# A change to a kernel

A Trainium2 kernel in Tile. Each change is traced through the code before it is run; then its result is given, and at the end why.

## The inputs

From the reference program:

~~~python
D_MODEL = 1024
BATCH = 1
SEQ = 512
DEPTH = 1
CHUNK = 64
N_META = 16
PAD_FRONT = CHUNK - N_META
SSD_EXPAND = 2
SSD_INNER = SSD_EXPAND * D_MODEL
SSD_HEAD_DIM = 64
SSD_HEADS = SSD_INNER // SSD_HEAD_DIM
SSD_GROUPS = 8
SSD_HPG = SSD_HEADS // SSD_GROUPS
SSD_STATE = 128
SSD_CONV = 4
SSD_GN = SSD_GROUPS * SSD_STATE
SSD_XBC = SSD_INNER + 2 * SSD_GN
POOL_WIDTH = D_MODEL
POOL_WINDOWS = (2, 4, 8, 16)
POOL_GROUPS = len(POOL_WINDOWS)
POOL_GROUP_DIM = POOL_WIDTH // POOL_GROUPS
N_BRANCH = 2
COL_Z = 0
COL_XBC = COL_Z + SSD_INNER
COL_DT = COL_XBC + SSD_XBC
COL_POOL = COL_DT + SSD_HEADS
COL_GATE = COL_POOL + POOL_WIDTH
IN_COLS = COL_GATE + N_BRANCH * D_MODEL
N_EXPERTS = 16
N_EXPERT_GROUPS = 4
EXPERTS_PER_GROUP = N_EXPERTS // N_EXPERT_GROUPS
TOP_K = 2
D_EXPERT = 512
DN_ALPHA = (2.0 * DEPTH) ** 0.25
DN_BETA = (8.0 * DEPTH) ** -0.25
LN_EPS = 1e-5
RMS_EPS = 1e-5
kernel_name = "hybrid_ssd_pool_moe_deepnorm"
~~~

The reference program's inputs, by name, type and shape:

~~~text
x: float32 [1, 512, 1024]
meta_tokens: float32 [16, 1024]
ln_in_g: float32 [1024]
ln_in_b: float32 [1024]
w_router: float32 [1024, 16]
w_in: float32 [1, 1024, 9248]
conv_w: float32 [1, 4, 4096]
conv_b: float32 [1, 4096]
dt_bias: float32 [1, 32]
a_log: float32 [1, 32]
d_skip: float32 [1, 32]
ssd_norm_w: float32 [1, 2048]
w_ssd_out: float32 [1, 2048, 1024]
w_pool: float32 [1, 4, 256, 256]
pool_scale: float32 [1, 1024]
b_gate: float32 [1, 2048]
w_out: float32 [1, 1024, 1024]
ln1_g: float32 [1, 1024]
ln1_b: float32 [1, 1024]
w_exp_gate: float32 [1, 16, 1024, 512]
w_exp_up: float32 [1, 16, 1024, 512]
w_exp_down: float32 [1, 16, 512, 1024]
ln2_g: float32 [1, 1024]
ln2_b: float32 [1, 1024]
~~~

## The kernel

This version passes the check below. Parts that the changes do not touch are left out, as marked.

~~~python
import itertools
import math
from contextlib import ExitStack
import concourse.bass as bass
import concourse.tile as tile
from concourse import mybir
from concourse._compat import with_exitstack
from concourse.masks import make_identity
F32 = mybir.dt.float32
F32R = mybir.dt.float32r
BF = mybir.dt.bfloat16
I32 = mybir.dt.int32
U32 = mybir.dt.uint32
AF = mybir.ActivationFunctionType
OP = mybir.AluOpType
AX = mybir.AxisListType
ENG = mybir.EngineType
D = 1024
NM = 16
S = 512
L = NM + S
HF = L // 2
KT = D // 128
INNER = 2048
GN = 1024
HEADS = 32
GROUPS = 8
COL_X = INNER
COL_B = COL_X + INNER
COL_C = COL_B + GN
COL_DT = COL_C + GN
COL_POOL = COL_DT + HEADS
COL_GATE = COL_POOL + D
NE = 16
DE = 512
ALPHA = 2.0 ** 0.25
LN_EPS = 1e-5
EPS2 = LN_EPS / ALPHA ** 2
RMS_EPS = 1e-5
NT = S // 128
NX = 10
CAP = 96
BK = 32
PW = 768
RP = 2
RX = 5
RZ = 2
RMW = 208
FX = 1
ZS = 0
HP1 = 1000
HP2 = -100
EXN = (2,3)
W1 = 0
GX = 1
AT = ((), ((6,0),(8,0),(14,0)), ((6,1),(8,1),(12,0),(14,1),(20,0)), ((6,2),(8,2),(12,1),(14,2),(20,1)))
LASTS = (3,3,"0",3,"1",2,"2",2,3,"3",3)
HFB = 4
SPL = (5,)
MXP = [(0,0),(0,1),(1,0),(1,1)]
QV = 0
# ... lines 62 to 64 left out
POOLED = {5:[(0,0),(0,1),(1,0),(1,1)],6:[(t,i) for t in range(4) for i in range(2)]}
MA = []
MS = [(0,0),(1,0)]
PX = 2
SG = 1
EV = (0, 3, 2)
NPRE = 4
FAR = 65536
SEED = float(0x5F3759DF) - 2.0 ** 22 - 2.0 ** 31
class InOrder:
    def __init__(self, tc, eng):
        self.tc, self.eng = tc, eng
    def __getattr__(self, name):
        f = getattr(self.eng, name)
        return lambda *a, **k: self.tc.keep_in_program_order(f(*a, **k))
@with_exitstack
def hybrid_kernel(ctx, tc, x, meta_tokens, ln_in_g, ln_in_b, w_router, w_in, conv_w, conv_b,
# ... lines 82 to 84 left out
    V, A, G, T, Q = nc.vector, nc.scalar, nc.gpsimd, nc.tensor, nc.sync
# ... lines 86 to 88 left out
    def flat(v):
        return v.rearrange("o c -> (o c)") if len(v.shape) == 2 else v
    def bcast_row(v, n):
        return bass.AP(tensor=v.tensor, offset=v.offset, ap=[[0, 128], [1, n]])
    consts = ctx.enter_context(tc.tile_pool(name="consts", bufs=1))
    dram = ctx.enter_context(tc.tile_pool(name="dram", bufs=1, space=bass.MemoryType.DRAM))
    rawp = ctx.enter_context(tc.tile_pool(name="raw", bufs=RP))
    ga = ctx.enter_context(tc.tile_pool(name="ga", bufs=1))
    h_dram = dram.tile([S, D], F32, name="h_dram")
    aD = dram.tile([HEADS, S], F32, name="aD")
    eD = dram.tile([HEADS, S], F32, name="eD")
    cD = dram.tile([HEADS, NT], F32, name="cD")
    h1_dram = dram.tile([S, D], F32, name="h1_dram")
    s_dram = dram.tile([4, 128, 2, S], F32, name="s_dram")
    o_dram = dram.tile([S, D], F32, name="o_dram")
    ident = consts.tile([128, 128], F32, name="ident")
    make_identity(nc, ident)
    mask = consts.tile([128, 128], F32, name="mask")
# ... lines 107 to 109 left out
    ones = consts.tile([128, 128], F32, name="ones")
    G.memset(ones, 1.0)
    onesb = consts.tile([128, 128], BF, name="onesb")
    G.memset(onesb, 1.0)
    tri = consts.tile([128, 128], BF, name="tri")
# ... lines 115 to 117 left out
    iota_r = consts.tile([128, 128], F32, name="iota_r")
    G.iota(iota_r, pattern=[[1, 128]], base=0, channel_multiplier=0, **exact)
    tokc = consts.tile([128, NT], F32, name="tokc")
    G.iota(tokc, pattern=[[128, NT]], base=-FAR, channel_multiplier=1, **exact)
    tokf = consts.tile([128, NT], F32, name="tokf")
    G.iota(tokf, pattern=[[128, NT]], base=0, channel_multiplier=1, **exact)
    rev4 = consts.tile([128, 4], F32, name="rev4")
    G.iota(rev4, pattern=[[-1, 4]], base=4, channel_multiplier=0, **exact)
    ohs = consts.tile([128, NT, NE], BF, name="ohs")
    oha = consts.tile([128, NT, 2, NE], F32, name="oha")
    rank = consts.tile([128, NT, 2], F32, name="rank")
    wts = consts.tile([128, NT, 2], F32, name="wts")
    sx = consts.tile([128, NT, 2], F32, name="sx")
    few = consts.tile([128, 8], F32, name="few")
    jc, epsc, epsq, ixl = (few[:, i:i + 1] for i in range(4))
    ixl = ixl.bitcast(I32)
    G.memset(jc, 0.0)
    G.memset(epsc, EPS2)
# ... lines 136 to 138 left out
    idx = consts.tile([128, NE], I32, name="idx")
    wsl = consts.tile([128, NE], F32, name="wsl")
    ixq = [consts.tile([128, NE], I32, name=f"ixq{i}") for i in range(2)]
    wq = [consts.tile([128, NE], F32, name=f"wq{i}") for i in range(2)]
    rest = consts.tile([128, NT], I32, name="rest")
    etab = consts.tile([1, 1 + NX], I32, name="etab")
    cols = consts.tile([128, 128], F32, name="cols")
    wrg = consts.tile([128, KT, NE], F32, name="wrg")
    sbB = consts.tile([128, 2 * NE], F32, name="sbB")
# ... lines 148 to 150 left out
    def col(c):
        return cols[:, c:c + 1]
    def rsqrt_steps(r, u, hv, src, scale, eps):
        yield V.tensor_scalar(hv, src, 0.5 * scale, 0.5 * eps, op0=OP.mult, op1=OP.add)
        yield V.tensor_scalar(r.bitcast(I32), hv.bitcast(I32), -0.5, SEED, op0=OP.mult, op1=OP.add)
        for _ in range(3):
            if r.shape[1] == 1:
# ... lines 158 to 165 left out
    def run(steps):
        for _ in steps:
            pass
    def weave(*steps):
        steps = list(steps)
        while steps:
            steps = [s_ for s_ in steps if next(s_, None) is not None]
    def ln_stats(pool, v, rows=128, e=LN_EPS):
        st = pool.tile([128, 2, 6], F32, name="st", tag="st", bufs=2)
        for i in range(2):
            V.bn_stats(st[:rows, i, :], v[:rows, i * 512:(i + 1) * 512])
        return ln_scale(pool, st, rows, e)
    def ln_scale(pool, st, rows=128, e=LN_EPS, between=None):
        mv = pool.tile([128, 8], F32, name="mv", tag="mv", bufs=2)
        mean, var, r, u, nb, hv = (mv[:rows, i:i + 1] for i in range(6))
        V.bn_aggr(mv[:rows, 0:2], st[:rows])
        if between:
            between(mean)
        run(rsqrt_steps(r, u, hv, var, 1.0, e))
        V.scalar_tensor_tensor(nb, mean, -1.0, r, op0=OP.mult, op1=OP.mult)
        return mean, r, nb
    hpool = ctx.enter_context(tc.tile_pool(name="hpool", bufs=1, side="right"))
    wsp = ctx.enter_context(tc.tile_pool(name="wsp", bufs=3, side="right"))
    nsp = [2]
    third = [True, True]
    def rows2(E, r, src, r0):
        n = r.shape[1] * 128
        E.dma_start(r.rearrange("p (q j) c -> p q (j c)", j=2),
                    src[r0:r0 + n, :].rearrange("(q p j) c -> p q (j c)", p=128, j=2))
    def cols2(v, k):
        c0 = k // 2 * 256 + k % 2
        return v[:, c0:c0 + 255:2]
    def halves(shape):
        nsp[0] += 1
        return [wsp.tile(list(shape), F32R, name=n, tag=n + "3" if o and nsp[0] % 3 == 0 else n,
                         bufs=1 if o and nsp[0] % 3 == 0 else 2) for n, o in zip(("wh", "wl"), third)]
    def split(src, n=1, E=None, copies=None):
        wh, wl = halves(src.shape)
        split_to(wh, wl, src, n, E, copies)
        return wh, wl
    def split_to(wh, wl, src, n=1, E=None, copies=None):
        m = src.shape[1] // n
        for i in range(n):
            c = slice(i * m, (i + 1) * m)
            if copies is None:
                A.copy(wh[:, c], src[:, c])
            elif i == 0:
                A.copy(wh, src)
            (E[i] if E else V).tensor_sub(wl[:, c], src[:, c], wh[:, c])
    with ExitStack() as p1:
        hH = hpool.tile([128, KT, L], F32R, name="hH")
        hL = [hpool.tile([128, n, L], F32R, name=f"hL{u}") for u, n in enumerate((4, 2, 2))]
        hH, hL = [hH[:, k, :] for k in range(KT)], [t[:, k, :] for t, n in zip(hL, (4, 2, 2)) for k in range(n)]
        cwc = hpool.tile([128, 128], F32, name="cwc")
        psB = p1.enter_context(tc.tile_pool(name="psB", bufs=4, space=bass.MemoryType.PSUM))
        psA_s = p1.enter_context(ExitStack())
        psA = psA_s.enter_context(tc.tile_pool(name="psA", bufs=2, space=bass.MemoryType.PSUM))
        grp_s = p1.enter_context(ExitStack())
        grp = grp_s.enter_context(tc.tile_pool(name="grp", bufs=2))
        pre = []
        for i in range(NPRE):
            t = grp.tile([128, L + 3], F32, name=f"pre{i}", bufs=1)
            G.memset(t[:, 0:3], 0.0)
            pre.append(t)
        rms = [grp.tile([128, RMW], F32, name=f"rm{i}", bufs=1) for i in range(2)]
        def pair(name):
            return grp.tile([128, 2, L], F32, name=name)
        def mm():
            return psA.tile([128, 2, 512], F32, name="mm", tag="mm")
        def ss(shape=(128, 512)):
            return psB.tile(list(shape), F32, name="ss", tag="ss")
        def load_win(c0, n):
            t = rawp.tile([128, KT, n], F32, name="raw", tag="raw")
            Q.dma_start(t, w_in[:, c0:c0 + n].rearrange("(k p) c -> p k c", p=128))
            return t
        def proj(ps, wh, wl, j=0):
            n = 0
            cs = slice(j * 128, (j + 1) * 128)
            for k in range(KT):
                for w, h in ((wh, hH), (wh, hL), (wl, hH)):
                    for i in range(2):
                        T.matmul(ps[:, i, :HF], lhsT=w[:, k, cs], rhs=h[k][:, i * HF:(i + 1) * HF],
                                 start=(n == 0), stop=(n == 3 * KT - 1))
                    n += 1
        def proj_half(ps, wh, wl, j, i):
            cs = slice(j * 128, (j + 1) * 128)
            n = 0
            for k in range(KT):
                for w, h in ((wh, hH), (wh, hL), (wl, hH)):
                    T.matmul(ps[:, i, :HF], lhsT=w[:, k, cs], rhs=h[k][:, i * HF:(i + 1) * HF],
                             start=(n == 0), stop=(n == 3 * KT - 1))
                    n += 1
        def proj512(ps, wh, wl, j=0):
            n = 0
            cs = slice(j * 128, (j + 1) * 128)
            for k in range(KT):
                for w, h in ((wh, hH), (wh, hL), (wl, hH)):
                    T.matmul(ps, lhsT=w[:, k, cs], rhs=h[k][:, NM:],
                             start=(n == 0), stop=(n == 3 * KT - 1))
                    n += 1
        npre = [0]
        def conv(ps, ct, o):
            p = pre[npre[0] % NPRE]
            npre[0] += 1
            A.copy(p[:, 3:].rearrange("p (i c) -> p i c", i=2), ps[:, :, :HF])
            V.tensor_scalar(o, p[:, 0:L], cwc[:, ct:ct + 1], None, op0=OP.mult)
            for k in range(1, 4):
                V.scalar_tensor_tensor(o, p[:, k:k + L], cwc[:, 32 * k + ct:32 * k + ct + 1], o,
                                       op0=OP.mult, op1=OP.add)
            A.activation(o, o, AF.Silu, bias=col(C_CB + ct))
            return o
        st, yst, yend = {}, {}, {}
        def g_x(g):
            MARK(f"x{g}")
            wh, wl = split(load_win(COL_X + g * 256, 256))
            xs = pair("x")
            for j in range(2):
                ps = mm()
                proj(ps, wh, wl, j)
                conv(ps, 2 * g + j, xs[:, j, :])
            st[g] = [[xs[:, j, :] for j in range(2)]]
        def g_bc(g):
            MARK(f"bc{g}")
            r = rawp.tile([128, KT, 256], F32, name="raw", tag="raw")
# ... lines 290 to 313 left out
        hd = hd_s.enter_context(tc.tile_pool(name="head", bufs=1, side="right"))
        def hbig(tag, bufs):
            return hd.tile([128, D if tag == "xt" else L], F32, name=tag, tag=tag, bufs=bufs)
        xt = [hbig("xt", NT) for _ in range(NT)]
        xm = hd.tile([NM, D], F32, name="xm")
        wdt = hd.tile([128, KT, HEADS], F32, name="wdt")
        packG = hd.tile([16, 128], F32, name="packG")
# ... lines 321 to 327 left out
        packA = hd.tile([128, 128], F32, name="packA")
        packB = hd.tile([128, 128], F32, name="packB")
        G.memset(packA, 0.0)
        def rows(v, r0, n):
            Q.dma_start(packA[r0:r0 + n, :], flat(v).rearrange("(t p) -> t p", p=128))
# ... lines 333 to 342 left out
        dsr = hd.tile([128, 2], F32, name="dsr")
# ... lines 344 to 346 left out
        def evac_h(dst, src, k, n):
            f = hbig("hf", HFB)[:, :n]
            h = hH[k][:, dst:dst + n]
            if k % 4 < EV[0]:
                A.activation(f, src, AF.Identity, bias=col(C_B + k), scale=col(C_G + k))
            else:
                V.tensor_scalar(f, src, col(C_G + k), col(C_B + k), op0=OP.mult, op1=OP.add)
            last_[A] = A.copy(h, f).ins
            E = G if k % 4 < EV[1] else V
            last_[E] = E.tensor_sub(hL[k][:, dst:dst + n], f, h).ins
            return 1
        ab = [hd.tile([128, n, 2], F32, name=f"ab{n}") for n in (3, 2)]
        rq = [hd.tile([128, 4, n], F32, name=f"rq{n}") for n in (3, 2)]
        G.memset(ab[0], 0.0)
        sums_ = hd.tile([128, 2], F32, name="sums_")
        def stats(v, n, o):
            s_ = hd.tile([128, 2, 6], F32, name="st", tag="st", bufs=3)
            for h in range(2):
                V.bn_stats(s_[:n, h, :], v[:n, h * 512:(h + 1) * 512])
            V.bn_aggr(o[:n], s_[:n])
        def chain(i, scale):
            yield from rsqrt_steps(rq[i][:, 0], rq[i][:, 1], rq[i][:, 2], ab[i][:, :, 1], scale, LN_EPS)
        def norm(v, n, i, c):
            V.tensor_scalar(v[:n], v[:n], ab[i][:n, c, 0:1], rq[i][:n, 0, c:c + 1],
                            op0=OP.subtract, op1=OP.mult)
        plain = V, A, G
        V, A, G = (InOrder(tc, e_) for e_ in plain)
        wdr = rawp.tile([128, KT, 4, HEADS], F32, name="raw", tag="raw")
# ... lines 375 to 386 left out
        for t in (2, 3):
            a_ = ab[1][:, t - 2, :]
            nm = sums_[:, t - 2:t - 1]
            jk = ga.tile([128, D], F32, name="jk", tag="M")
# ... lines 391 to 395 left out
        def split_p0(i):
            c = slice(2 * i, 2 * i + 2)
            A.copy(wp0_[0][:, c], wp0[:, c])
            G.tensor_sub(wp0_[1][:, c], wp0[:, c], wp0_[0][:, c])
# ... lines 400 to 429 left out
        V, A, G = plain
# ... lines 431 to 436 left out
        gb = ga.tile([128, 2, D], F32, name="gb", tag="M")
# ... lines 438 to 453 left out
        V.tensor_scalar(du, de, 1.0, None, op0=OP.add)
# ... lines 455 to 457 left out
        V.tensor_scalar(dq, dd, 0.0, None, op0=OP.is_equal)
# ... lines 459 to 463 left out
        V.scalar_tensor_tensor(dv, dv, 0.0, du, op0=OP.max, op1=OP.add)
        acol = hd.tile([128, 1], F32, name="acol")
        A.activation(acol, col(C_AL), AF.Exp)
        V.tensor_scalar(acol, acol, -1.0, None, op0=OP.mult)
        V.tensor_scalar(de, dv, acol, None, op0=OP.mult)
# ... lines 469 to 483 left out
        t96 = hpool.tile([128, NT, 96], F32, name="t96")
        t96m = hpool.tile([NM, 96], F32, name="t96m")
# ... lines 486 to 492 left out
        cdB = hpool.tile([128, HEADS, NT], F32, name="cdB")
# ... lines 494 to 497 left out
        accp = ap_s.enter_context(tc.tile_pool(name="accp", bufs=1, side="right", reuse_waits="tile"))
        acc = [accp.tile([128, D], F32, name=f"acc{t}") for t in range(NT)]
        pooled = [accp.tile([128, 4, S], F32, name=f"pooled{i}") for i in range(2)]
        def gate(c0, b0, sg):
            MARK("gate")
            wh, wl = split(load_win(c0, 256))
            ps = mm()
            for j in range(2):
                proj512(ps[:, j, :], wh, wl, j)
            for j in range(2):
                last_[A] = A.activation(sg[j], ps[:, j, :], AF.Sigmoid, bias=col(b0 + j)).ins
        def g_pool(gi):
            MARK(f"pool{gi}")
            r = load_win(COL_POOL + gi * 256, 256) if gi else None
            rp = rawp.tile([128, 2, 256], F32, name="raw", tag="raw")
            Q.dma_start(rp, w_pool[0, gi].rearrange("(j p) c -> p j c", p=128))
            wh, wl = split(r) if gi else wp0_
            pm = ga.tile([128, 4, S], F32R, name="pm", tag="yHL")
            mH, mL = pm[:, :2, :], pm[:, 2:, :]
            pw = [pair("x"), pair("bc"), pair("bc")]
            for j in range(2):
# ... lines 519 to 530 left out
                o = grp.tile([128, S], F32, name="po", tag="y")
# ... lines 532 to 534 left out
            ze = ga.tile([128, 4, S], F32, name="ze")
# ... lines 536 to 555 left out
        wr = rawp.tile([128, 3, KT, NE], F32, name="raw", tag="raw")
# ... lines 557 to 568 left out
        def heads(v, n=4):
            return v.rearrange("p (h c) -> p h c", h=n)
        def ssd_a(g):
# ... lines 572 to 574 left out
            M = ga.tile([128, 4, S], F32, name="M")
            A.dma_start(M, bass.AP(tensor=aD.tensor, offset=aD.offset + h0 * S,
                                   ap=[[0, 128], [S, 4], [1, S]]))
            ze = ga.tile([128, 4, S], F32, name="ze")
# ... lines 579 to 597 left out
            Bk = grp.tile([128, NT, 128], F32, name="Bk", bufs=1)
# ... lines 599 to 603 left out
            Bm = grp.tile([NM, 128], F32, name="Bm", bufs=1)
            A.copy(Bm, pm[:NM, 0:128])
            Xm = grp.tile([NM, 256], F32, name="Xm", bufs=1)
            V.tensor_mul(heads(Xm), heads(pm[:NM, 128:384]),
                         t96m[:, 64 + h0:68 + h0, None].to_broadcast([NM, 4, 64]))
            XP = ga.tile([128, 2, NT, 256], F32, name="XP")
            X, prev = XP[:, 0], XP[:, 1]
            Xd = grp.tile([128, NT - 1, 256], F32, name="Xd", bufs=1)
# ... lines 612 to 625 left out
            cbm = grp.tile([128, S], F32, name="cbm", bufs=1)
# ... lines 627 to 641 left out
        def ssd_b(g):
# ... lines 643 to 646 left out
            for j in range(2):
# ... lines 648 to 657 left out
                y = grp.tile([128, S], F32, name="y")
# ... lines 659 to 664 left out
            yy = ga.tile([128, 4, S], F32R, name="yy", tag="yHL" if g + 1 < GROUPS else "M")
# ... lines 666 to 707 left out
        def out_w(g):
            r = rawp.tile([128, 2, D], F32, name="raw", tag="raw")
            Q.dma_start(r, w_ssd_out[0, g * 256:(g + 1) * 256, :].rearrange("(j p) c -> p j c", p=128))
            return split(r)
        def gate_pair(q):
            return pair(("x", "bc")[q % 2])[:, :, :S]
# ... lines 714 to 719 left out
        for g in range(GROUPS):
# ... lines 721 to 724 left out
            OL = 2
# ... lines 726 to 740 left out
        def cols(w):
            return [[t[:, k, :] for k in range(4)] for t in w]
        def wo_half(hf):
            for u in range(2):
                r = rawp.tile([128, 4, 512], F32, name="raw", tag="raw")
# ... lines 746 to 752 left out
                else:
                    if u:
                        w0 = hpool.tile([128, 4, 512], F32R, name="wo", tag="hL0")
                        w1 = [hpool.tile([128, 2, 512], F32R, name="wo", tag=f"hL{i}") for i in (1, 2)]
# ... lines 757 to 760 left out
                    else:
                        w = hpool.tile([128, 2, 4, 512], F32R, name="wo", tag="hH")
# ... lines 763 to 767 left out
        def mix(t):
            MARK(f"mix{t}")
            c = slice(t * 128, (t + 1) * 128)
            mt = ga.tile([128, 2, KT, 128], F32R, name="mt", tag=("ze", "XP", "yHL", "M")[t])
            mixT.append(mt)
            for i in range(2):
# ... lines 774 to 777 left out
                m = grp.tile([128, 4, 128], F32, name="mix", tag="y")
# ... lines 779 to 783 left out
        def out_mm(t, hf, stages=None, at=()):
            pso = (ss() if PX == 2 else mm()[:, PX, :]) if (t, hf) == (0, 0) else psC.tile([128, 512], F32, name="pso")
            ops = [(k, w, i) for k in range(KT) for w, i in ((0, 0), (1, 0), (0, 1))]
            for n, (k, w, i) in enumerate(ops):
                for r in [r for m, r in at if m == n]:
                    next(stages[r])
                MARK(f"wo{t}{hf}")
                T.matmul(pso, lhsT=mixT[t][:, i, k, :], rhs=wo[hf][k // 4][w][k % 4],
                         start=(n == 0), stop=(n == 3 * KT - 1))
            return pso
# ... lines 794 to 804 left out
        lnp = p1.enter_context(tc.tile_pool(name="lnp", bufs=2, reuse_waits="tile"))
        vt = [lnp.tile([128, D], F32, name=f"v{t}", bufs=1) for t in range(NT)]
        g1B = lnp.tile([128, D], F32, name="g1B", bufs=1)
        b1B = lnp.tile([128, D], F32, name="b1B", bufs=1)
        rawx = [ctx.enter_context(tc.tile_pool(name=f"rawx{i}", bufs=1, side="right", reuse_waits="tile"))
                for i in range(RX)]
        wg, wu, wd = w_exp_gate[0], w_exp_up[0], w_exp_down[0]
        order = [g * 4 + k for k in range(4) for g in range(4)]
        first = rawx[RX - 1].tile([128, 4, 512], F32, name="raw", tag="raw")
        xT = hpool.tile([128, KT, 128], F32, name="xT", tag="hL1")
        xg1 = hpool.tile([128, D], F32, name="xg1", tag="hL2")
# ... lines 816 to 819 left out
        hb = hpool.tile([128, 2, 2048], F32, name="hb", tag="hH")
        early = [hpool.tile([128, 4, 512], F32, name="rawh", tag="hL0"), hb[:, 0, :].rearrange("p (k c) -> p k c", k=4)]
        with tc.high_priority():
            G_ = InOrder(tc, G)
# ... lines 824 to 830 left out
        wg_ = [early[0], wsp.tile([128, 4, 512], F32, name="raww", tag="wh3", bufs=1)]
        wu_ = [early[1], first]
        for r, src, r0 in ((wg_[1], wg[order[0]], 512), (wg_[0], wg[order[0]], 0), (wu_[0], wu[order[0]], 0)):
            rows2(Q, r, src, r0)
        iw = ss()[:, :2 * NE]
        def small(name, n=1, dt=F32):
            return lnp.tile([128, n], dt, name=name, tag=name, bufs=1)
        sta = [lnp.tile([128, 2, 6], F32, name=f"sta{t}", bufs=1) for t in range(NT)]
        def post(t, hf, pso):
            c = slice(hf * 512, (hf + 1) * 512)
            V.scalar_tensor_tensor(vt[t][:, c], vt[t][:, c], ALPHA, pso, op0=OP.mult, op1=OP.add)
            V.bn_stats(sta[t][:, hf, :], vt[t][:, c])
        def rmax(o, i):
            V.tensor_reduce(out=o, in_=i, op=OP.max, axis=AX.X)
        def router(t):
            MARK(f"router{t}")
            v = vt[t]
            hT = lnp.tile([128, KT, 128], F32, name="hT", bufs=1)
# ... lines 849 to 927 left out
            with tc.high_priority(offset=HP2) if t >= NT - 2 else ExitStack():
# ... lines 929 to 933 left out
                for k in range(2):
# ... lines 935 to 940 left out
                    R = lnp.tile([128, 128], F32, name="R", tag=f"R{k}", bufs=1)
# ... lines 942 to 944 left out
        def place(t):
            MARK("place")
            if not xps:
                xps.extend(psC.tile([128, 4, 128], F32, name="pso") for _ in range(2))
            for k in range(KT):
                T.matmul(xps[k // 4][:, k % 4, :CAP], lhsT=cols2(vt[t], k), rhs=R0s[t][:, :CAP],
                         start=(t == 0 and k % 4 == 0), stop=(t == NT - 1 and k % 4 == 3))
# ... lines 952 to 954 left out
        psC = p1.enter_context(tc.tile_pool(name="psC", bufs=4, space=bass.MemoryType.PSUM, reuse_waits="tile"))
        stages = [router(t) for t in range(NT)]
        T_, T = T, InOrder(tc, T)
        for hf in range(2):
# ... lines 959 to 965 left out
        T = T_
# ... lines 967 to 969 left out
        def to_idx(dst, src):
            return V.tensor_scalar(dst, src, float(FAR), None, op0=OP.add)
# ... lines 972 to 977 left out
        for i in range(2):
            sel = xg1[:, 512 + 128 * i:640 + 128 * i]
            T.matmul(pq[:, 2 * NE * i:2 * NE * (i + 1)], lhsT=sel, rhs=iws, start=True, stop=True)
            V.tensor_scalar(ixq[i], pq[:, 2 * NE * i:2 * NE * i + NE], 2.0 + 2.0 * i, few[:, 4 + i:5 + i],
                            op0=OP.mult, op1=OP.add)
            V.tensor_copy(wq[i], pq[:, 2 * NE * i + NE:2 * NE * (i + 1)])
    rawz = ctx.enter_context(tc.tile_pool(name="rawz", bufs=RZ, reuse_waits="tile"))
    mo = ctx.enter_context(tc.tile_pool(name="mo", bufs=2, reuse_waits="tile"))
    psG = ctx.enter_context(tc.tile_pool(name="psG", bufs=3, space=bass.MemoryType.PSUM, reuse_waits="tile"))
    psT = ctx.enter_context(tc.tile_pool(name="psT", bufs=3, space=bass.MemoryType.PSUM, reuse_waits="tile"))
    psY = ctx.enter_context(tc.tile_pool(name="psY", bufs=1, space=bass.MemoryType.PSUM, reuse_waits="tile"))
    nu = [0]
    def hb_(i):
        return lambda shape, dt: hb[:, i, :].rearrange("p (k c) -> p k c", c=shape[2])
    def tile_of(pool, tag, **kw):
        return lambda shape, dt: pool.tile(list(shape), dt, name="raw", tag=tag, **kw)
# ... lines 994 to 999 left out
    def slot(shape, dt=F32):
        nu[0] += 1
        return places[(nu[0] - 1) % len(places)](shape, dt)
    def fetch(src, n):
        rs = []
        for u in range(2):
            r = slot((128, n // 128, src.shape[1]))
            if n == 512:
                rows2(Q, r, src, u * n)
            else:
                Q.dma_start(r, src[u * n:(u + 1) * n, :].rearrange("(k p) c -> p k c", p=128))
            rs.append(r)
        return rs
    XG = [mo.tile([128, D], F32, name="xg", bufs=1), xg1]
# ... lines 1014 to 1016 left out
    def off(ix):
        return bass.IndirectOffsetOnAxis(ap=ix, axis=0)
    def lim(v):
        return dict(bounds_check=v.shape[0] - 1, oob_is_err=False)
    def gather(dst, src, ix):
        n = ix.shape[0]
        return G.indirect_dma_start(out=dst[:n], out_offset=None, in_=src, in_offset=off(ix), **lim(src))
    def scatter(dst, src, ix, **kw):
        n = ix.shape[0]
        return G.indirect_dma_start(out=dst, out_offset=off(ix), in_=src[:n], in_offset=None, **lim(dst), **kw)
    hT = mo.tile([128, 4, 128], F32, name="hT", bufs=1)
    def xprep(xg, n=CAP):
        MARK("xprep")
        for i in range(2):
            p = psT.tile([128, 4, 128], F32, name="pt")
            for k in range(4):
                T.transpose(p[:, k, :n], cols2(xg[:n], 4 * i + k), ident[:n, :n])
            if i:
                V.tensor_copy(xT[:, 4:, :n], p[:, :, :n])
            else:
                A.copy(xT[:, :4, :n], p[:, :, :n])
    def quad(p, lhs, rhs, m, **kw):
        for j in range(4):
            T.matmul(p[BK * j:BK * (j + 1), m], lhsT=lhs(j), rhs=rhs(j), **kw)
    def gu(src, ws=None):
        MARK("gu")
        ws = ws or fetch(src, 512)
        ps = psG.tile([128, DE], F32, name="gu")
        for n in range(KT):
            w, k = ws[n // 4], n % 4
            quad(ps, lambda j: xT[:, n, BK * (j // 2):BK * (j // 2) + BK],
                 lambda j: w[:, k, 256 * (j % 2):256 * (j % 2) + 256], slice(0, 256), start=(n == 0), stop=False)
            quad(ps, lambda j: xT[:, n, 2 * BK:3 * BK], lambda j: w[:, k, 128 * j:128 * j + 128],
                 slice(256, 384), start=False, stop=(n == KT - 1))
        return ps
    def gu_all(src):
        ws = fetch(src, 512)
        ps = psG.tile([128, DE], F32, name="gu")
        for n in range(KT):
            T.matmul(ps, lhsT=xT[:, n, :], rhs=ws[n // 4][:, n % 4, :], start=(n == 0), stop=(n == KT - 1))
        return ps
    def silu(pg, n=384):
        MARK("act")
        sg = mo.tile([128, DE], F32, name="sg", bufs=SG)
        A.activation(sg[:, :n], pg[:, :n], AF.Silu)
        return sg
    def act(pg, pu, n=384):
        sg = silu(pg, n)
        V.tensor_mul(sg[:, :n], sg[:, :n], pu[:, :n])
        return sg
    def htr(h, n=3):
        MARK("htr")
        p = psT.tile([128, 4, 128], F32, name="pt")
        for k in range(n):
            T.transpose(p[:, k, :], h[:, k * 128:(k + 1) * 128], ident)
        if n:
            A.copy(hT[:, :n], p[:, :n])
    def htr_split(h, hhl):
        MARK("htr")
        p = psT.tile([128, 4, 128], F32, name="pt")
        for k in range(3):
            T.transpose(p[:, k, :], h[:, k * 128:(k + 1) * 128], ident)
        for k in range(3):
            if k == 2:
                v = p[:, k, :].rearrange("p (a c) -> p a c", a=4)
                h, l = (hhl[:, i, :, 2 * BK:] for i in range(2))
            else:
                v = p[:, k, :].rearrange("p (b u c) -> p u b c", b=2, u=2)
                h, l = (hhl[:, i, k::2, :2 * BK].rearrange("p u (b c) -> p u b c", b=2) for i in range(2))
            A.copy(h, v)
            V.tensor_sub(l, v, h)
    def down(src, ws=None):
        MARK("down")
        ws = ws or fetch(src, 256)
        p = psY.tile([128, 2, 512], F32, name="py")
        for n in range(4):
            u, k = n // 2, n % 2
            w = ws[u]
            quad(p[:, 0], lambda j: hT[:, k, 2 * BK * (j // 2) + BK * u:2 * BK * (j // 2) + BK * u + BK],
                 lambda j: w[:, k, 512 * (j % 2):512 * (j % 2) + 512], slice(0, 512), start=(n == 0), stop=(n == 3))
            quad(p[:, 1], lambda j: hT[:, 2, BK * n:BK * n + BK], lambda j: w[:, k, 256 * j:256 * j + 256],
                 slice(0, 256), start=(n == 0), stop=(n == 3))
        return p
    def down_all(src):
        ws = fetch(src, 256)
        p = psY.tile([128, 2, 512], F32, name="py")
        for n in range(4):
            for hf in range(2):
                T.matmul(p[:, hf, :], lhsT=hT[:, n, :], rhs=ws[n // 2][:, n % 2, hf * 512:(hf + 1) * 512],
                         start=(n == 0), stop=(n == 3))
        return p
    def down_split(us, hhl):
        MARK("down")
        py = [psG.tile([128, 512], F32, name="pye", tag="gu")[:CAP] for _ in range(2)]
        for u in range(2):
            wh, wl = us[u]
            ms = [(k, n, hf) for k in range(2) for n in range(3) for hf in range(2)]
            if u == 1:
                ms.sort(key=lambda m: m[2])
            for k, n, hf in ms:
                x_, ww = ((0, wh), (0, wl), (1, wh))[n]
                T.matmul(py[hf], lhsT=hhl[:, x_, 2 * u + k, :], rhs=ww[:, k, hf * 512:(hf + 1) * 512],
                         start=(u == 0 and k == 0 and n == 0), stop=(u == 1 and k == 1 and n == 2))
        return py
    def fl(v):
        return v.rearrange("p a b -> p (a b)")
    def apart(ins, n):
        for o in [o for a in adds[-n:] for o in a]:
            tc.declare_no_dep(ins, o, reason="experts of different groups have no token in common")
        if len(adds) > n:
            for o in adds[-n - 1]:
                tc.add_manual_dep(ins, o.name,
                                  mybir.DependencyInfo(mybir.DependencyClass.Sync, mybir.DependencyReason.DATA),
                                  reason="the last expert of the group")
    def add_rows(p, i):
        ys = mo.tile([128, 768], F32, name="ys")
        both = []
        for q, (c, n) in enumerate(((slice(0, 512), 2), (slice(512, 768), 4))):
            A.activation(ys[:, c], p[:, q, :1024 // n], AF.Copy, scale=col_of(wq[q], i))
            sc = scatter(o_dram[:, :].rearrange("s (h c) -> (s h) c", h=n), ys[:, c], col_of(ixq[q], i),
                         compute_op=OP.add).ins
            apart(sc, 3)
            both.append(sc)
        tc.declare_no_dep(both[1], both[0], reason="different tokens")
        adds.append(both)
        return both
    gb2 = []
    def ln2_cols():
        mv = mo.tile([128, 8], F32, name="mv", tag="mv", bufs=5)
        return [mv[:, i:i + 1] for i in range(8)], mv[:, 0:2]
    def scale_steps(c, st=None, shift=False):
        mean, var, _, r, u, nb, hv, _ = c
        if st is not None:
            yield V.bn_aggr(st[1], st[0])
        yield from rsqrt_steps(r, u, hv, var, 1.0 if st else 1.0 / D, EPS2)
        if shift and st:
            yield V.scalar_tensor_tensor(nb, mean, -1.0, r, op0=OP.mult, op1=OP.mult)
        elif shift:
            yield V.tensor_mul(nb, mean, r)
    def ln2_apply(v, o, mean, r, c=slice(0, D)):
        V.scalar_tensor_tensor(o[:, c], v[:, c], mean, gb2[0][:, c], op0=OP.subtract, op1=OP.mult)
        V.scalar_tensor_tensor(o[:, c], o[:, c], r, gb2[1][:, c], op0=OP.mult, op1=OP.add)
    def gather_o(og, ix, E):
        E.memset(og, 0.0)
        gather(og, o_dram[:, :], ix)
        return og
    def add_part(py, w_, og, on, st, hf):
        c = slice(hf * 512, (hf + 1) * 512)
        V.scalar_tensor_tensor(on[:, hf, :], py[hf], w_, og[:, c], op0=OP.mult, op1=OP.add)
        V.bn_stats(st[:, hf, :], on[:, hf, :])
    def finish_rows(py, w_, ix, og):
        on, st = spare[0], bn_tile()
        for hf in range(2):
            add_part(py, w_, og, on, st, hf)
        scatter(o_dram[:, :], fl(on), ix)
        c, ag = ln2_cols()
        weave(scale_steps(c, (st, ag)))
        ln2_apply(fl(on), og, c[0], c[3])
        scatter(out, og, ix)
    def bn_tile():
        return mo.tile([128, 2, 6], F32, name="st", tag="st", bufs=3)
    def finish(py, w_, ix, og, on, o):
        MARK("fin")
        junk = fl(spare[0])
        mv = mo.tile([128, NT + 1, 2], F32, name="mvf", bufs=1)
        rs = mo.tile([128, 4, NT + 1], F32, name="rsf", bufs=1)
        st, st0 = bn_tile(), bn_tile()
        def sums(t):
            mean, var, nm = mv[:, t + 1, 0:1], mv[:, t + 1, 1:2], rs[:, 3, t + 1:t + 2]
            A.activation(junk, o[t], AF.Copy, scale=1.0 / D, accum_out=mean)
            yield A.activation(nm, mean, AF.Copy, scale=-D ** -0.5)
            A.activation(junk, o[t], AF.Square, bias=nm, scale=D ** -0.5, accum_out=var)
        PC = 1024
        pieces = [slice(c, c + PC) for c in range(0, D, PC)]
        def root(i):
            A.activation(rs[:, 0, i:i + 1], mv[:, i, 1:2], AF.Sqrt, bias=epsc)
        def scales(i, neg=False):
            r, u, hv, nb = (rs[:, k, i:i + 1] for k in range(4))
            yield V.tensor_scalar(hv, mv[:, i, 1:2], EPS2, -0.5, op0=OP.add, op1=OP.mult)
            yield V.reciprocal(r, r)
            yield V.tensor_scalar(u, r, r, hv, op0=OP.mult, op1=OP.mult)
            yield V.tensor_scalar(r, u, 1.5, r, op0=OP.add, op1=OP.mult)
            if neg:
                yield V.tensor_scalar(nb, r, mv[:, i, 0:1], -1.0, op0=OP.mult, op1=OP.mult)
        def norm(i, v, src=None):
            for c in pieces:
                yield V.tensor_scalar(v[:, c], (v if src is None else src)[:, c], mv[:, i, 0:1], rs[:, 0, i:i + 1],
                                      op0=OP.subtract, op1=OP.mult)
        def scaled(i, v):
            A.activation(v, v, AF.Identity, bias=rs[:, 3, i:i + 1], scale=rs[:, 0, i:i + 1])
        def gain(v, E):
            for c in pieces:
                yield E.tensor_mul(v[:, c], v[:, c], gb2[0][:, c])
        def parts():
            for hf in range(2):
                c = slice(hf * 512, (hf + 1) * 512)
                yield V.scalar_tensor_tensor(on[:CAP, hf, :], py[hf], w_, og[:CAP, c], op0=OP.mult, op1=OP.add)
                yield V.bn_stats(st[:, hf, :], on[:, hf, :])
        def stats(s_, v, i):
            for hf in range(2):
                yield V.bn_stats(s_[:, hf, :], v[:, hf * 512:(hf + 1) * 512])
        def store(t):
            return scatter(out, o[t], rest[:, t:t + 1], compute_op=OP.add).ins
# ... lines 1220 to 1241 left out
        weave(itertools.chain(norm(0, og, fl(on)), gain(og, V)), scales(3, neg=True))
# ... lines 1243 to 1253 left out
        sts.append(store(3))
        for n, s_ in enumerate(sts):
            for o_ in sts[:n]:
                tc.declare_no_dep(s_, o_, reason="different rows")
    def overflow():
        pn = psY.tile([128, 2, 512], F32, name="py")[:, 0, :]
        for q in range(NT):
            T.matmul(pn[:, :NE], lhsT=onesb, rhs=ohs[:, q, :], start=(q == 0), stop=(q == NT - 1))
        ov = hpool.tile([128, NT * 96], F32, name="ov", tag="t96")
        cnt, ntx, inc, base, jk2 = (ov[:, n * NE:(n + 1) * NE] for n in range(5))
        bk = ov[:, 80:88].rearrange("p (t k) -> p t k", k=2)
        efl = ov[:, 88:89 + NX]
        cmpt = ov[0:1, 104:104 + NX * NE].rearrange("p (j e) -> p j e", e=NE)
        V.tensor_copy(cnt, pn[:, :NE])
        V.tensor_scalar(ntx, cnt, float(CAP), None, op0=OP.is_gt)
        for lim in range(CAP + 128, S, 128):
            V.scalar_tensor_tensor(ntx, cnt, float(lim), ntx, op0=OP.is_gt, op1=OP.add)
        V.tensor_tensor_scan(inc, ones[:, :NE], ntx, 0.0, op0=OP.mult, op1=OP.add)
        V.tensor_sub(base, inc, ntx)
        for t in range(NT):
            for k in range(2):
                V.scalar_tensor_tensor(jk2, oha[:, t, k, :], 1.0, base, op0=OP.mult, op1=OP.mult,
                                       accum_out=bk[:, t, k:k + 1])
        V.scalar_tensor_tensor(sx, bk, 128.0, rank, op0=OP.mult, op1=OP.add)
        V.tensor_scalar(sx, sx, 1.0 - CAP, None, op0=OP.add)
        V.scalar_tensor_tensor(sx, rank, float(CAP), sx, op0=OP.is_ge, op1=OP.mult)
        V.tensor_scalar(sx, sx, -1.0, None, op0=OP.add)
        V.tensor_tensor(out=cmpt, in0=inc[0:1, None, :].to_broadcast([1, NX, NE]),
                        in1=iota_r[0:1, 0:NX, None].to_broadcast([1, NX, NE]), op=OP.is_le)
        V.tensor_reduce(out=efl[0:1, 1:1 + NX], in_=cmpt, op=OP.add, axis=AX.X)
        V.tensor_scalar(efl[0:1, 1:1 + NX], efl[0:1, 1:1 + NX], float(NE - 1), None, op0=OP.min)
        V.tensor_copy(efl[0:1, 0:1], inc[0:1, NE - 1:NE])
        V.tensor_copy(etab, efl[0:1, :])
    def col_of(v, i):
        return v[:, order[i]:order[i] + 1]
    def ix_of(i):
        return idx[:CAP, order[i]:order[i] + 1]
    adds = []
    gather(XG[1], h1_dram[:, :], ix_of(1))
    hs = {}
    last = NE - 1
    for i, e in enumerate(order[:last]):
        if i:
            gather(XG[(i + 1) % 2], h1_dram[:, :], ix_of(i + 1))
        pg = gu(wg[e], None if i else wg_)
        if i:
            htr(hs.pop(i - 1))
        hs[i] = act(pg, gu(wu[e], None if i else wu_))
        xprep(XG[(i + 1) % 2])
        if i:
            add_rows(down(wd[order[i - 1]]), i - 1)
        else:
            with tc.high_priority(offset=-200):
                overflow()
    e = order[last]
    wg_, wp_ = fetch(wg[e], 512), fetch(wd[order[last - 1]], 256)
    wu_, wd_ = fetch(wu[e], 512), fetch(wd[e], 256)
    r = slot((128, 2, D))
    gb2 += [r[:, 0, :], r[:, 1, :]]
# ... lines 1313 to 1319 left out
    after = nu[0]
    og = fv[NT]
    G.memset(og, 0.0)
    G.memset(fl(spare[1])[CAP:], 0.0)
    go = gather(og, o_dram[:, :], ix_of(last)).ins
    apart(go, 2)
    plain = V, A, G, Q, T
    pg = gu(None, wg_)
    V, A, T = (InOrder(tc, e_) for e_ in (V, A, T))
    htr(hs.pop(last - 1))
    sg = silu(pg)
    for sc in add_rows(down(None, wp_), last - 1):
        tc.declare_no_dep(sc, go, reason="experts of different groups have no token in common")
    with tc.issue_after(sc):
        G.dma_start(gb2[0], bcast_row(ln2_g, D))
    for w, (wh, wl) in zip(wd_, us):
        A.copy(wh, w)
        V.tensor_sub(wl, w, wh)
    pu = gu(None, wu_)
    V.tensor_mul(sg[:, :384], sg[:, :384], pu[:, :384])
    htr_split(sg, hhl)
    A.activation(epsq, epsc, AF.Sqrt)
    py = down_split(us, hhl)
    G, Q = (InOrder(tc, e_) for e_ in (G, Q))
    on = spare[1]
    finish(py, col_of(wsl, last)[:CAP], ix_of(last), og, on, fv[:NT])
    V, A, G, Q, T = plain
    V.tensor_copy(ixl[:CAP], ix_of(last))
    nx = nc.values_load(etab[0:1, 0:1], min_val=0, max_val=NX)
    nu[0] = after
    with tc.For_i(0, nx, 1) as j:
        ex = nc.values_load(etab[0:1, bass.ds(j + 1, 1)], engines=[ENG.SP], min_val=0, max_val=NE - 1)
        scatter(o_dram[:, :], fl(on), ixl[:CAP])
        V.memset(ixl, FAR)
        sr = mo.tile([128, NT, 2], F32, name="sr", bufs=1)
        V.tensor_scalar(sr, sx, jc, None, op0=OP.subtract)
        V.tensor_scalar(jc, jc, 128.0, None, op0=OP.add)
        pi = psT.tile([128, 512], F32, name="pt")
        for t in range(NT):
            for k in range(2):
                R = fl(spare[0])[:, 128 * k:128 * k + 128]
                V.tensor_scalar(R, iota_r, sr[:, t, k:k + 1], None, op0=OP.is_equal)
                tw = mo.tile([128, 2], F32, name="twx")
# ... lines 1363 to 1365 left out
        ixx = mo.tile([128, 1], I32, name="ixx", bufs=1)
        wx = mo.tile([128, 1], F32, name="wx", bufs=1)
        to_idx(ixx, pi[:, 0:1])
        V.tensor_copy(wx, pi[:, 1:2])
        V.memset(XG[0], 0.0)
        gather(XG[0], h1_dram[:, :], ixx)
        ox = gather_o(slot((128, 2, D))[:, 0, :], ixx, V)
        xprep(XG[0], 128)
        e1 = bass.ds(ex, 1)
        hx = act(gu_all(wg[e1].rearrange("o d f -> (o d) f")), gu_all(wu[e1].rearrange("o d f -> (o d) f")), DE)
        htr(hx, 4)
        p = down_all(wd[e1].rearrange("o d f -> (o d) f"))
        finish_rows([p[:, 0, :], p[:, 1, :]], wx, ixx, ox)
DBG = lambda *a: None
MARK = lambda *a: None
_INS = ["x", "meta_tokens", "ln_in_g", "ln_in_b", "w_router", "w_in", "conv_w", "conv_b", "dt_bias",
        "a_log", "d_skip", "ssd_norm_w", "w_ssd_out", "w_pool", "pool_scale", "b_gate", "w_out",
        "ln1_g", "ln1_b", "w_exp_gate", "w_exp_up", "w_exp_down", "ln2_g", "ln2_b"]
_OUTS = [((1, S, D), "float32")]
def kernel(**inputs):
# ... lines 1386 to 1392 left out
    for name in _INS:
        a = _np.ascontiguousarray(inputs[name])
        arrays[f"in_{name}_dram"] = a
        args.append(nc.dram_tensor(f"in_{name}_dram", a.shape, _mybir.dt.from_np(a.dtype), kind="ExternalInput").ap())
    for i, (shape, dtype) in enumerate(_OUTS):
        dt = _mybir.dt.from_np(_np.dtype(dtype))
        args.append(nc.dram_tensor(f"out_{i}_dram", shape, dt, kind="ExternalOutput").ap())
# ... lines 1400 to 1404 left out
~~~

## The check

Each version is built for the chip and then run in the instruction-level simulator with its race detector on. The run must end, and the outputs must be finite and agree with the reference within bounds. A version can fail by a data race, a semaphore race, a deadlock, NaN or inf, wrong values, a read of memory that it has not written, or a refusal by the build. The simulator fills memory that was never written with NaN and refuses most reads of bytes that still belong to an earlier tile. Tile gives a tile its slot at its first write; tiles of one tag take their slots in the order in which the code first writes them, while other ready work may be reordered; a deadlock over slots is found when the kernel is built. The race detector takes semaphore waits and drains, with what follows from them, as order. Queue order serves between TensorE's matmuls and transposes, except in the row-tile case below; on another engine it does not order a compute instruction's write after an earlier compute instruction's read, whatever the distance. It also counts as data races, when nothing orders them, two engines on one PSUM bank and 32-partition quadrant, reads included; two matmuls from different row tiles of one tiling mode into one bank and quadrant; and two Pool instructions in which different Q7 cores both read or both write the same 16 partitions, the cores being counted from each operand's start partition. A wait on an engine's compute instruction covers its earlier compute instructions. Most reads of SBUF or PSUM bytes last written under another tensor's name are refused, padding included.

## Change 1, to the kernel above

~~~diff
--- before.py
+++ after.py
@@ -45,7 +45,7 @@
 RP = 2
 RX = 5
 RZ = 2
-RMW = 208
+RMW = 192
 FX = 1
 ZS = 0
 HP1 = 1000
@@ -142,6 +142,7 @@
     wq = [consts.tile([128, NE], F32, name=f"wq{i}") for i in range(2)]
     rest = consts.tile([128, NT], I32, name="rest")
     etab = consts.tile([1, 1 + NX], I32, name="etab")
+    ctab = consts.tile([1, NE], I32, name="ctab")
     cols = consts.tile([128, 128], F32, name="cols")
     wrg = consts.tile([128, KT, NE], F32, name="wrg")
     sbB = consts.tile([128, 2 * NE], F32, name="sbB")
@@ -983,7 +984,7 @@
             V.tensor_copy(wq[i], pq[:, 2 * NE * i + NE:2 * NE * (i + 1)])
     rawz = ctx.enter_context(tc.tile_pool(name="rawz", bufs=RZ, reuse_waits="tile"))
     mo = ctx.enter_context(tc.tile_pool(name="mo", bufs=2, reuse_waits="tile"))
-    psG = ctx.enter_context(tc.tile_pool(name="psG", bufs=3, space=bass.MemoryType.PSUM, reuse_waits="tile"))
+    psG = ctx.enter_context(tc.tile_pool(name="psG", bufs=2, space=bass.MemoryType.PSUM, reuse_waits="tile"))
     psT = ctx.enter_context(tc.tile_pool(name="psT", bufs=3, space=bass.MemoryType.PSUM, reuse_waits="tile"))
     psY = ctx.enter_context(tc.tile_pool(name="psY", bufs=1, space=bass.MemoryType.PSUM, reuse_waits="tile"))
     nu = [0]
@@ -1038,31 +1039,46 @@
     def quad(p, lhs, rhs, m, **kw):
         for j in range(4):
             T.matmul(p[BK * j:BK * (j + 1), m], lhsT=lhs(j), rhs=rhs(j), **kw)
-    def gu(src, ws=None):
+    gu3 = psG.tile([128, 256], F32, name="gu3", bufs=1)
+    py3 = psY.tile([128, 256], F32, name="py3")
+    V.memset(gu3, 0.0)
+    V.memset(py3, 0.0)
+    def gu(ws):
         MARK("gu")
-        ws = ws or fetch(src, 512)
-        ps = psG.tile([128, DE], F32, name="gu")
+        ps = psG.tile([128, 256], F32, name="gu")
         for n in range(KT):
             w, k = ws[n // 4], n % 4
             quad(ps, lambda j: xT[:, n, BK * (j // 2):BK * (j // 2) + BK],
-                 lambda j: w[:, k, 256 * (j % 2):256 * (j % 2) + 256], slice(0, 256), start=(n == 0), stop=False)
-            quad(ps, lambda j: xT[:, n, 2 * BK:3 * BK], lambda j: w[:, k, 128 * j:128 * j + 128],
-                 slice(256, 384), start=False, stop=(n == KT - 1))
+                 lambda j: w[:, k, 256 * (j % 2):256 * (j % 2) + 256], slice(0, 256),
+                 start=(n == 0), stop=(n == KT - 1))
         return ps
+    def third_block(i):
+        return tc.If(cnts[i] > 2 * BK)
+    def gu_third(i, ws):
+        with third_block(i):
+            for q, w2 in enumerate(ws):
+                for n in range(KT):
+                    w, k = w2[n // 4], n % 4
+                    quad(gu3, lambda j: xT[:, n, 2 * BK:3 * BK], lambda j: w[:, k, 128 * j:128 * j + 128],
+                         slice(128 * q, 128 * q + 128), start=(n == 0), stop=(n == KT - 1))
+        return gu3
     def gu_all(src):
         ws = fetch(src, 512)
         ps = psG.tile([128, DE], F32, name="gu")
         for n in range(KT):
             T.matmul(ps, lhsT=xT[:, n, :], rhs=ws[n // 4][:, n % 4, :], start=(n == 0), stop=(n == KT - 1))
         return ps
-    def silu(pg, n=384):
+    def silu(pg, n=256):
         MARK("act")
         sg = mo.tile([128, DE], F32, name="sg", bufs=SG)
         A.activation(sg[:, :n], pg[:, :n], AF.Silu)
         return sg
-    def act(pg, pu, n=384):
-        sg = silu(pg, n)
+    def act(pg, pu, n=256, p3=None, sg=None):
+        sg = sg or silu(pg, n)
         V.tensor_mul(sg[:, :n], sg[:, :n], pu[:, :n])
+        if p3 is not None:
+            A.activation(sg[:, 256:384], p3[:, :128], AF.Silu)
+            V.tensor_mul(sg[:, 256:384], sg[:, 256:384], p3[:, 128:])
         return sg
     def htr(h, n=3):
         MARK("htr")
@@ -1085,24 +1101,26 @@
                 h, l = (hhl[:, i, k::2, :2 * BK].rearrange("p u (b c) -> p u b c", b=2) for i in range(2))
             A.copy(h, v)
             V.tensor_sub(l, v, h)
-    def down(src, ws=None):
+    def down(i, ws):
         MARK("down")
-        ws = ws or fetch(src, 256)
-        p = psY.tile([128, 2, 512], F32, name="py")
+        p = psY.tile([128, 512], F32, name="py")
         for n in range(4):
             u, k = n // 2, n % 2
             w = ws[u]
-            quad(p[:, 0], lambda j: hT[:, k, 2 * BK * (j // 2) + BK * u:2 * BK * (j // 2) + BK * u + BK],
+            quad(p, lambda j: hT[:, k, 2 * BK * (j // 2) + BK * u:2 * BK * (j // 2) + BK * u + BK],
                  lambda j: w[:, k, 512 * (j % 2):512 * (j % 2) + 512], slice(0, 512), start=(n == 0), stop=(n == 3))
-            quad(p[:, 1], lambda j: hT[:, 2, BK * n:BK * n + BK], lambda j: w[:, k, 256 * j:256 * j + 256],
-                 slice(0, 256), start=(n == 0), stop=(n == 3))
+        with third_block(i):
+            for n in range(4):
+                w, k = ws[n // 2], n % 2
+                quad(py3, lambda j: hT[:, 2, BK * n:BK * n + BK], lambda j: w[:, k, 256 * j:256 * j + 256],
+                     slice(0, 256), start=(n == 0), stop=(n == 3))
         return p
     def down_all(src):
         ws = fetch(src, 256)
-        p = psY.tile([128, 2, 512], F32, name="py")
+        p = [psG.tile([128, 512], F32, name="pye", tag="gu") for _ in range(2)]
         for n in range(4):
             for hf in range(2):
-                T.matmul(p[:, hf, :], lhsT=hT[:, n, :], rhs=ws[n // 2][:, n % 2, hf * 512:(hf + 1) * 512],
+                T.matmul(p[hf], lhsT=hT[:, n, :], rhs=ws[n // 2][:, n % 2, hf * 512:(hf + 1) * 512],
                          start=(n == 0), stop=(n == 3))
         return p
     def down_split(us, hhl):
@@ -1132,7 +1150,7 @@
         ys = mo.tile([128, 768], F32, name="ys")
         both = []
         for q, (c, n) in enumerate(((slice(0, 512), 2), (slice(512, 768), 4))):
-            A.activation(ys[:, c], p[:, q, :1024 // n], AF.Copy, scale=col_of(wq[q], i))
+            A.activation(ys[:, c], (p, py3)[q], AF.Copy, scale=col_of(wq[q], i))
             sc = scatter(o_dram[:, :].rearrange("s (h c) -> (s h) c", h=n), ys[:, c], col_of(ixq[q], i),
                          compute_op=OP.add).ins
             apart(sc, 3)
@@ -1256,7 +1274,7 @@
             for o_ in sts[:n]:
                 tc.declare_no_dep(s_, o_, reason="different rows")
     def overflow():
-        pn = psY.tile([128, 2, 512], F32, name="py")[:, 0, :]
+        pn = psY.tile([128, 512], F32, name="py")
         for q in range(NT):
             T.matmul(pn[:, :NE], lhsT=onesb, rhs=ohs[:, q, :], start=(q == 0), stop=(q == NT - 1))
         ov = hpool.tile([128, NT * 96], F32, name="ov", tag="t96")
@@ -1265,6 +1283,7 @@
         efl = ov[:, 88:89 + NX]
         cmpt = ov[0:1, 104:104 + NX * NE].rearrange("p (j e) -> p j e", e=NE)
         V.tensor_copy(cnt, pn[:, :NE])
+        V.tensor_copy(ctab, cnt[0:1])
         V.tensor_scalar(ntx, cnt, float(CAP), None, op0=OP.is_gt)
         for lim in range(CAP + 128, S, 128):
             V.scalar_tensor_tensor(ntx, cnt, float(lim), ntx, op0=OP.is_gt, op1=OP.add)
@@ -1289,22 +1308,23 @@
     def ix_of(i):
         return idx[:CAP, order[i]:order[i] + 1]
     adds = []
+    with tc.high_priority():
+        overflow()
+    cnts = [nc.values_load(ctab[0:1, e:e + 1], engines=[ENG.PE], min_val=0, max_val=S) for e in order]
     gather(XG[1], h1_dram[:, :], ix_of(1))
     hs = {}
     last = NE - 1
     for i, e in enumerate(order[:last]):
         if i:
             gather(XG[(i + 1) % 2], h1_dram[:, :], ix_of(i + 1))
-        pg = gu(wg[e], None if i else wg_)
+        wg2, wu2 = (fetch(wg[e], 512), fetch(wu[e], 512)) if i else (wg_, wu_)
+        pg = gu(wg2)
         if i:
             htr(hs.pop(i - 1))
-        hs[i] = act(pg, gu(wu[e], None if i else wu_))
+        hs[i] = act(pg, gu(wu2), p3=gu_third(i, (wg2, wu2)))
         xprep(XG[(i + 1) % 2])
         if i:
-            add_rows(down(wd[order[i - 1]]), i - 1)
-        else:
-            with tc.high_priority(offset=-200):
-                overflow()
+            add_rows(down(i - 1, fetch(wd[order[i - 1]], 256)), i - 1)
     e = order[last]
     wg_, wp_ = fetch(wg[e], 512), fetch(wd[order[last - 1]], 256)
     wu_, wd_ = fetch(wu[e], 512), fetch(wd[e], 256)
@@ -1324,19 +1344,18 @@
     go = gather(og, o_dram[:, :], ix_of(last)).ins
     apart(go, 2)
     plain = V, A, G, Q, T
-    pg = gu(None, wg_)
+    pg = gu(wg_)
     V, A, T = (InOrder(tc, e_) for e_ in (V, A, T))
     htr(hs.pop(last - 1))
     sg = silu(pg)
-    for sc in add_rows(down(None, wp_), last - 1):
+    for sc in add_rows(down(last - 1, wp_), last - 1):
         tc.declare_no_dep(sc, go, reason="experts of different groups have no token in common")
     with tc.issue_after(sc):
         G.dma_start(gb2[0], bcast_row(ln2_g, D))
     for w, (wh, wl) in zip(wd_, us):
         A.copy(wh, w)
         V.tensor_sub(wl, w, wh)
-    pu = gu(None, wu_)
-    V.tensor_mul(sg[:, :384], sg[:, :384], pu[:, :384])
+    act(None, gu(wu_), p3=gu_third(last, (wg_, wu_)), sg=sg)
     htr_split(sg, hhl)
     A.activation(epsq, epsc, AF.Sqrt)
     py = down_split(us, hhl)
@@ -1375,7 +1394,7 @@
         hx = act(gu_all(wg[e1].rearrange("o d f -> (o d) f")), gu_all(wu[e1].rearrange("o d f -> (o d) f")), DE)
         htr(hx, 4)
         p = down_all(wd[e1].rearrange("o d f -> (o d) f"))
-        finish_rows([p[:, 0, :], p[:, 1, :]], wx, ixx, ox)
+        finish_rows(p, wx, ixx, ox)
 DBG = lambda *a: None
 MARK = lambda *a: None
 _INS = ["x", "meta_tokens", "ln_in_g", "ln_in_b", "w_router", "w_in", "conv_w", "conv_b", "dt_bias",
~~~

### Trace

1. The hunks, in order.
- `RMW` 208 to 192: each `rms` tile shrinks by 64 bytes per partition.
- `ctab`: new I32 `[1, 16]` tile in `consts`.
- `psG` bufs 3 to 2: tag `gu` has two slots.
- `gu3` (psG, bufs=1) and `py3` (psY): new `[128, 256]` PSUM tiles, zeroed by VectorE. `gu` keeps columns 0:256. The third token block moves to `gu_third`, under `tc.If(cnts[i] > 2 * BK)`.
- `silu`/`act`: default n=256, `sg[:, 256:384]` comes from `p3`.
- `down`: `p` is one bank, the third block goes to `py3` under the If. `down_all` takes two `gu` slots.
- `add_rows` reads `(p, py3)[q]`.
- `overflow`: `pn` is one bank, and it writes `ctab`.
- `overflow()` moves before the loop, sixteen `values_load` on `ENG.PE` follow, and the fetches move to the callers.
- The tail and the `For_i` body use the new signatures.

2. PSUM banks, each tile padded to whole banks. Before: psG 3, psT 3, psY 2, total 8. After: `gu` 2, `gu3` 1, `pt` 3, `py` 1 (2048 bytes), `py3` 1, total 8. It fits exactly.

3. `RMW` and `ctab`. The uses of `rms` lie in lines left out, so whether a slice exceeds 192 is not decided here. `ctab` adds 64 bytes at most before padding, against 128 freed.

4. Do two `gu` slots suffice? Trip 0: `pg` takes slot 0, `gu(wu2)` takes slot 1. `pg` is freed by the Silu, `pu` by `V.tensor_mul(sg[:, :n], sg[:, :n], pu[:, :n])`. That multiply needs `sg` (bufs=SG=1), whose previous tile is freed by `htr(hs.pop(i - 1))`, which precedes it in the code and uses tag `pt`. Trip 7's `pg` waits for trip 6's Silu only. In the tail `down_split` takes both slots, after `silu(pg)` and the multiply in `act` have read them. In `For_i` both `gu_all` tiles are read by `act` before `down_all` writes its two. No slot cycle appears on `gu`.

5. Raw weight slots. In trip i the four tiles of `wg2` and `wu2` now stay live until `gu_third` ends, and the two `wd` tiles come after. The list `places` is left out. The printed tail already fetches eight tiles plus `r` before any use, through the same rotation, so it likely has room for four live ones.

6. Do accumulation flags clash? In `gu`, `quad` j writes partitions 32j:32j+32, one quadrant each, with `start=(n == 0)`. The Trainium skill, page "PSUM — Partial Sum Buffer", says groups in different quadrants of a bank are independent. In `gu_third`, q=0 runs n=0..7 into columns 0:128, then q=1 starts with `start=True` into 128:256. That clears the bank's written-bits, not its data, and group q=0 is complete by then. Columns 0:128 keep their sums and are only read. In `down`, `py3` has its own bank and one group per quadrant. All lhsT operands span 128 partitions, so no second row tile is involved. The flags are sound.

7. Who writes `gu3` and `py3` when the If is skipped? `V.memset(gu3, 0.0)` and `V.memset(py3, 0.0)` are 4-byte VectorE writes to PSUM, which are legal, under the tiles' own names, ahead of every reader. With `cnts[i]` = 50 and no earlier taken block, `sg[:, 256:384]` = Silu(0)·0 = 0. With an earlier taken block, `gu3` holds that expert's finite sums. `htr` still transposes k=2 into `hT[:, 2]`, so no read meets unwritten bytes.

8. Can stale third-block values reach the output? The condition 50 > 64 fails exactly when ranks 64..95 are empty. `add_rows` q=1 scales `py3` by `wq[1]` and scatters by `ixq[1]`. An empty slot's index comes from `pq` times 4 plus `few[:, 5:6]`, whose value is left out. The scatter drops out-of-range rows through `oob_is_err=False`, and `tokc` is based at `-FAR`, so empty slots are built to land far out of range; should one land in range, its weight multiplies a finite value. For the last expert, `down_split` feeds all 96 rows, and rows 64:95 use `ix_of(last)` and `wsl`. The old code also produced non-zero rows there, from earlier gathers left in `XG`, so those indices and weights already had to discard them. With 1024 assignments over 16 experts the mean count is 64, so both branches are likely to run.

9. Index of `cnts`. It is built `for e in order`, so `cnts[i]` belongs to `order[i]`. `gu_third(i, ...)` uses `wg[order[i]]`, and `down(i - 1, fetch(wd[order[i - 1]], 256))` pairs i-1 with i-1. Trip 14 handles expert `order[14]` and down 13; the tail covers down 14 and `gu_third(15)`. They match.

10. `xT` order. `gu_third(i)` is evaluated as an argument before `act`, hence before `xprep(XG[(i + 1) % 2])` overwrites `xT`. The read and later write are on one tile that Tile tracks. An If block is scheduled as a unit and contains only TensorE matmuls.

11. Moved `overflow()`. It reads `ohs`, `oha` and `rank`, written by `router` earlier in the code. `ov` takes tag `t96`, whose tile was used in the SSD part. `pn` is the first `py` tile and is freed by `V.tensor_copy(cnt, pn[:, :NE])` before `down(0)`. `V.tensor_copy(ctab, cnt[0:1])` converts exact fp32 counts to I32 in SBUF, shape `[1, 16]` on both sides, and precedes the loads. The range 0..512 covers any count.

12. Two engines on one bank. `A.activation(sg[:, 256:384], p3[:, :128], AF.Silu)` and the VectorE read of `p3[:, 128:]` share the `gu3` bank; the multiply waits for the Silu through `sg[:, 256:384]`. The next trip's If writes `gu3` on TensorE after both reads, and writes `py3` after the ScalarE copy in `add_rows`. These are write-after-read edges into a conditional block on an untouched, tracked tile, with no `declare_no_dep` on them. When the block is skipped, the ScalarE read of trip i+1 follows the VectorE read of trip i through `sg`: `htr` read it after that multiply, and the new `sg` waits for the slot. `py3` is read by ScalarE alone.

13. Tail. `sg or silu(pg, n)` takes the truth value of a tile; the Trainium skill does not say how that evaluates. `cnts` is loaded on PE only, and the blocks hold PE work only, including the two traced through `InOrder(tc, T)`. Sixteen values stay live in PE registers until used; the Trainium skill does not say how many there are. These points cannot be followed to a failure from the printed lines.

14. Weighing. No fault follows from the printed code: banks total 8, flags are sound, skipped blocks leave written finite data. The open risks are builder matters, ranked: a refusal over PE registers or the PE-only If, then unseen `rms` slices, then a missed wait around an If. The riskiest new access is the read of `gu3` and `py3` after a skipped block, closed by the two `V.memset` lines. The forecast is a pass, with moderate confidence.

Verdict before the run: it passes the check (chance of passing: 57 in 100).

### Result

The version passed the check.

## Why change 1 passed

A near version read memory that it had not written, or went out of bounds:

~~~text
RuntimeError: Attempt to read data for psum tensor gu_7236 (id: 299) accessed memory that's potentially conflicting with
  - gu_6991 (line 1044, id: 291)
~~~

From that version to this one (the hunks that bear on the fault; 3 others are left out):

~~~diff
--- before.py
+++ after.py
@@ -1040,4 +1040,8 @@
         for j in range(4):
             T.matmul(p[BK * j:BK * (j + 1), m], lhsT=lhs(j), rhs=rhs(j), **kw)
+    gu3 = psG.tile([128, 256], F32, name="gu3", bufs=1)
+    py3 = psY.tile([128, 256], F32, name="py3")
+    V.memset(gu3, 0.0)
+    V.memset(py3, 0.0)
     def gu(ws):
         MARK("gu")
@@ -1052,12 +1056,11 @@
         return tc.If(cnts[i] > 2 * BK)
     def gu_third(i, ws):
-        ps = psG.tile([128, 256], F32, name="gu")
         with third_block(i):
             for q, w2 in enumerate(ws):
                 for n in range(KT):
                     w, k = w2[n // 4], n % 4
-                    quad(ps, lambda j: xT[:, n, 2 * BK:3 * BK], lambda j: w[:, k, 128 * j:128 * j + 128],
+                    quad(gu3, lambda j: xT[:, n, 2 * BK:3 * BK], lambda j: w[:, k, 128 * j:128 * j + 128],
                          slice(128 * q, 128 * q + 128), start=(n == 0), stop=(n == KT - 1))
-        return ps
+        return gu3
     def gu_all(src):
         ws = fetch(src, 512)
@@ -1101,22 +1104,22 @@
     def down(i, ws):
         MARK("down")
-        p = psY.tile([128, 2, 512], F32, name="py")
+        p = psY.tile([128, 512], F32, name="py")
         for n in range(4):
             u, k = n // 2, n % 2
             w = ws[u]
-            quad(p[:, 0], lambda j: hT[:, k, 2 * BK * (j // 2) + BK * u:2 * BK * (j // 2) + BK * u + BK],
+            quad(p, lambda j: hT[:, k, 2 * BK * (j // 2) + BK * u:2 * BK * (j // 2) + BK * u + BK],
                  lambda j: w[:, k, 512 * (j % 2):512 * (j % 2) + 512], slice(0, 512), start=(n == 0), stop=(n == 3))
         with third_block(i):
             for n in range(4):
                 w, k = ws[n // 2], n % 2
-                quad(p[:, 1], lambda j: hT[:, 2, BK * n:BK * n + BK], lambda j: w[:, k, 256 * j:256 * j + 256],
+                quad(py3, lambda j: hT[:, 2, BK * n:BK * n + BK], lambda j: w[:, k, 256 * j:256 * j + 256],
                      slice(0, 256), start=(n == 0), stop=(n == 3))
         return p
     def down_all(src):
         ws = fetch(src, 256)
-        p = psY.tile([128, 2, 512], F32, name="py")
+        p = [psG.tile([128, 512], F32, name="pye", tag="gu") for _ in range(2)]
         for n in range(4):
             for hf in range(2):
-                T.matmul(p[:, hf, :], lhsT=hT[:, n, :], rhs=ws[n // 2][:, n % 2, hf * 512:(hf + 1) * 512],
+                T.matmul(p[hf], lhsT=hT[:, n, :], rhs=ws[n // 2][:, n % 2, hf * 512:(hf + 1) * 512],
                          start=(n == 0), stop=(n == 3))
         return p
@@ -1148,5 +1151,5 @@
         both = []
         for q, (c, n) in enumerate(((slice(0, 512), 2), (slice(512, 768), 4))):
-            A.activation(ys[:, c], p[:, q, :1024 // n], AF.Copy, scale=col_of(wq[q], i))
+            A.activation(ys[:, c], (p, py3)[q], AF.Copy, scale=col_of(wq[q], i))
             sc = scatter(o_dram[:, :].rearrange("s (h c) -> (s h) c", h=n), ys[:, c], col_of(ixq[q], i),
                          compute_op=OP.add).ins
~~~

The weakest place is the pair of reads that run whether or not `tc.If(cnts[i] > 2 * BK)` is taken. `act` reads `p3`, and `add_rows` reads `py3`.

The deciding rule comes from the check's statement and the message, not from a skill page: most reads of bytes last written under another tile's name are refused.

In the near version `gu_third` took a fresh `ps = psG.tile([128, 256], F32, name="gu")` and wrote it only inside the If. For an expert with at most 64 tokens nothing wrote that tile, so its slot kept an earlier tile's bytes. The message shows this: `gu_7236` is read while the bytes belong to `gu_6991`. The reader is not named and is likely `A.activation(sg[:, 256:384], p3[:, :128], AF.Silu)`. The near `down` had the same shape in `p[:, 1]` (not run that far).

Here `gu3` and `py3` are each allocated once, and `V.memset(gu3, 0.0)` and `V.memset(py3, 0.0)` write them before any read. A skipped block leaves zeros or an earlier expert's finite sums under the same name. The kernel before the change was protected because `gu` and `down` wrote the third block on every trip.

The simulator pass does not settle behaviour on the chip (not run).

The trace in hindsight. Step 7 decided it: it asked who writes `gu3` and `py3` when the If is skipped and closed on the two `V.memset` lines, which step 14 named again.

Steps 3, 5 and 8 rested on left-out lines. Step 3 left the `rms` slices open. Step 5 inferred room from the unseen `places`. Step 8 assumed that empty slots are discarded, through the unseen `few[:, 5:6]`, and its remark on rows left in `XG` was a guess.

For the simulator and these inputs, the pass settles the doubts of steps 3, 5 and 13: `RMW = 192` suffices, and sixteen PE loads, PE-only If blocks and `sg or silu(pg, n)` build. The race detector reported nothing around the blocks.

To carry over. When matmuls move under a `tc.If` while the readers of their PSUM tile stay outside it, follow the skipped path and check that the tile was written under its own name before that read. A tile freshly taken from its tag and written only inside the If is not written on that path, whereas a tile set by a memset outside the If before the read, as `gu3` and `py3` are here, is.
